# A change to a kernel

A Trainium2 kernel in Tile for eight cores. Each change is traced through the code before it is run; then its result is given, and at the end why.

## The inputs

From the reference program:

~~~python
D_MODEL = 2048
BATCH = 1
SEQ = 1024
DEPTH = 1
D_MIX = D_MODEL
D_BRANCH = D_MIX // 4
RWKV_HEAD = 64
RWKV_HEADS = D_BRANCH // RWKV_HEAD
RWKV_LORA_W = 64
RWKV_LORA_A = 64
RWKV_GN_EPS = 64e-5
ATT_HEAD = 64
ATT_Q_HEADS = D_BRANCH // ATT_HEAD
ATT_KV_HEADS = 2
ATT_GROUP = ATT_Q_HEADS // ATT_KV_HEADS
WINDOW = 128
ATT_BLOCK = WINDOW
NEG_INF = -1e30
POOL_WINDOWS = (2, 4, 8, 16)
POOL_GROUPS = len(POOL_WINDOWS)
POOL_CH = D_BRANCH // POOL_GROUPS
SGU_CHUNK = 128
SGU_GROUPS = 4
SGU_CH = D_BRANCH // SGU_GROUPS
LN_EPS = 1e-5
NORM_EPS = 1e-6
A_COLS = 3 * D_BRANCH + RWKV_LORA_W + RWKV_LORA_A
B_COLS = D_BRANCH + 2 * ATT_KV_HEADS * ATT_HEAD
C_COLS = D_BRANCH
D_COLS = 2 * D_BRANCH
G_COLS = D_MIX
D_IN = A_COLS + B_COLS + C_COLS + D_COLS + G_COLS
SPLITS = (A_COLS, A_COLS + B_COLS, A_COLS + B_COLS + C_COLS, A_COLS + B_COLS + C_COLS + D_COLS)
kernel_name = 'hybrid_parallel_rwkv7_swa_pool_sgu'
_first_inputs = setup_float32
~~~

The reference program's inputs, by name, type and shape, before any split over the cores:

~~~text
x: bfloat16 [1, 1024, 2048]
pre_norm_w: bfloat16 [1, 2048]
post_norm_w: bfloat16 [1, 2048]
w_in: bfloat16 [1, 2048, 6016]
shift_mu: bfloat16 [1, 1664]
rwkv_w0: bfloat16 [1, 512]
rwkv_w_up: bfloat16 [1, 64, 512]
rwkv_a0: bfloat16 [1, 512]
rwkv_a_up: bfloat16 [1, 64, 512]
rwkv_k_k: bfloat16 [1, 512]
rwkv_k_a: bfloat16 [1, 512]
rwkv_r_k: bfloat16 [1, 8, 64]
rwkv_ln_w: bfloat16 [1, 512]
rwkv_ln_b: bfloat16 [1, 512]
attn_sinks: bfloat16 [1, 8]
pool_w: bfloat16 [1, 4, 128, 128]
pool_scale: bfloat16 [1, 512]
sgu_norm_w: bfloat16 [1, 512]
sgu_w: bfloat16 [1, 4, 128, 128]
sgu_b: bfloat16 [1, 4, 128]
w_out: bfloat16 [1, 2048, 2048]
~~~

## The kernel

This version passes the check below. Parts that the changes do not touch are left out, as marked.

~~~python
import numpy as np
import ml_dtypes
import concourse.bass as bass
from concourse import mybir
BF = mybir.dt.bfloat16
F32 = mybir.dt.float32
I32 = mybir.dt.int32
OP = mybir.AluOpType
AF = mybir.ActivationFunctionType
AX = mybir.AxisListType
MUL, ADD, SUB, MAX = OP.mult, OP.add, OP.subtract, OP.max
GROUPS = [list(range(8))]
H = slice(64, 128)
LO = slice(0, 64)
T = 1024
CW = float(np.exp(-0.5))
def input_shard_spec():
    g4 = ("core_a", "core_b")
    return {
        "w_out": (None, None, "hbm"),
        "post_norm_w": (None, "hbm"),
        "pool_w": (None, g4, None, None),
        "sgu_w": (None, g4, None, None),
        "sgu_b": (None, g4, None),
    }
# ... lines 26 to 28 left out
    cols = [(s == t)]
# ... lines 30 to 34 left out
    return np.concatenate([np.asarray(c, np.float32) for c in cols], axis=1).astype(ml_dtypes.bfloat16)
# ... lines 36 to 56 left out
def kernel(tc, ins, outs):
    nc = tc.nc
    V, S, P, PE, SY = nc.vector, nc.scalar, nc.gpsimd, nc.tensor, nc.sync
# ... lines 60 to 64 left out
    pool_ctx = tc.sbuf_pool(name="per", bufs=1)
    wk_ctx = tc.sbuf_pool(name="wrk", bufs=1)
    mm_ctx = tc.psum_pool(name="pmm", bufs=4)
    pk_ctx = tc.psum_pool(name="pwk", bufs=4)
    with pool_ctx as pool, wk_ctx as wk, mm_ctx as pmm, pk_ctx as pwk, \
            nc.allow_non_contiguous_dma(reason="column slices"), nc.allow_low_precision(reason="bf16"):
        def tl(shape, dt=BF, name=None):
            return pool.tile(shape, dt, name=name)
        def wt(shape, dt, tag):
            return wk.tile(shape, dt, name=tag, tag=tag)
        def ps(shape=(128, 512), dt=F32):
            return pwk.tile(list(shape), dt, name="wkp", tag="wkp")
        pid = SY.partition_id()
        pidA = S.partition_id()
        pidV = V.partition_id()
        w_in = ins["w_in"][0].rearrange("(a p) n -> p a n", p=128)
        arena = tl([128, 16384], BF, "arena")
# ... lines 82 to 85 left out
        cns = tl([128, 11 * 128], BF, "cns")
        S.dma_start(out=cns[:, 0:128], in_=cns_d[:, 0:128])
        ident = cns[:, 0:128]
        prew_b = tl([128, 16], BF, "prew_b")
        S.dma_start(out=prew_b[:], in_=ins["pre_norm_w"][0].rearrange("(a p) -> p a", p=128))
        magic = tl([128, 4], F32, "magic")
        V.memset(magic[:], float(0x5F3759DF))
        warm = tl([128, 1], F32, "warm")
        act(out=warm[:], in_=magic[:, 0:1], func=AF.Tanh)
        def wload(dst, col, n):
            SY.dma_start(out=dst, in_=w_in[:, :, bass.ds(pid * 64 + col, n)])
        wlo = arena[:, 6144:8192].rearrange("p (a n) -> p a n", a=16)
        wkv = arena[:, 8192:12288].rearrange("p (a n) -> p a n", a=16)
        wg = {k: tl([128, 16, 128], BF, "wg" + k) for k in ("rk", "qv", "cu", "ba", "cd")}
        wdv = tl([128, 16, 64], BF, "wdv")
        wc = arena[:, 14336:16384].rearrange("p (a n) -> p a n", a=16)
        SY.dma_start(out=wlo[:], in_=w_in[:, :, 1536:1664])
        wload(wg["rk"][:, :, 0:64], 0, 64)
        wload(wg["rk"][:, :, 64:128], 512, 64)
        NP = 12
        par_b = tl([128, NP], BF, "par_b")
        P.memset(par_b[:], 0.0)
        rk2 = tl([128, 2], BF, "rk2")
# ... lines 109 to 118 left out
            def pload(col, ap, rows):
                SY.dma_start(out=par_b[rows, col:col + ap.shape[1]], in_=ap)
# ... lines 121 to 139 left out
        lnw_b = tl([128, 64], BF, "lnw_b")
        par = tl([128, NP], F32, "par")
        prew = tl([128, 16], F32, "prew")
        V.tensor_copy(out=prew[:], in_=prew_b[:])
        sink = tl([128, 1], F32, "sink")
        hp = tl([128, 8], F32, "hp")
        def param_math():
            P.tensor_copy(out=wup[LO, 1, 0:64], in_=wup[LO, 0, 64:128])
            P.tensor_copy(out=aup[H, 1, 0:64], in_=aup[H, 0, 64:128])
            V.tensor_copy(out=par[:], in_=par_b[:])
            V.tensor_copy(out=par[LO, 0:3], in_=par_b[H, 0:3])
            V.tensor_copy(out=par[LO, 4:8], in_=par_b[H, 4:8])
            V.tensor_scalar(out=par[:, 8:10], in0=par[:, 8:10], scalar1=0.5, scalar2=None, op0=MUL)
            V.tensor_scalar(out=hp[:, 0:2], in0=par[:, 4:6], scalar1=0.5, scalar2=None, op0=MUL)
            V.tensor_scalar(out=hp[:, 2:3], in0=par[:, 7:8], scalar1=0.5, scalar2=None, op0=MUL)
            V.tensor_scalar(out=hp[:, 3:4], in0=par[:, 7:8], scalar1=-0.5, scalar2=1.0, op0=MUL, op1=ADD)
            V.tensor_scalar(out=hp[:, 4:8], in0=par[:, 0:4], scalar1=-1.0, scalar2=1.0, op0=MUL, op1=ADD)
        def rsqrt(dst, v, n):
            a = wt([128, n], F32, "rsq_a")
            V.tensor_scalar(out=a[:].bitcast(I32), in0=v.bitcast(I32), scalar1=1, scalar2=None,
                            op0=OP.arith_shift_right)
            V.tensor_tensor(out=dst.bitcast(I32), in0=magic[:, 0:n], in1=a[:].bitcast(I32), op=SUB)
            for _ in range(2):
                V.tensor_tensor(out=a[:], in0=dst, in1=dst, op=MUL)
                V.scalar_tensor_tensor(out=a[:], in0=a[:], scalar=-0.5, in1=v, op0=MUL, op1=MUL)
                V.scalar_tensor_tensor(out=dst, in0=a[:], scalar=1.5, in1=dst, op0=ADD, op1=MUL)
        hq = tl([128, 8, 4, 4, 128], BF, "hq")
        hT = [arena[:, 12288 + 512 * i:12800 + 512 * i].rearrange("p (a n) -> p a n", a=4) for i in range(4)]
        loT = tl([128, 2 + T], BF, "loT")
        kAll = tl([128, 8, 128], BF, "kAll")
        vAll = tl([128, 8 * 64], BF, "vAll")
# ... lines 171 to 177 left out
        ssq = tl([128, 2], F32, "ssq")
# ... lines 179 to 181 left out
        V.scalar_tensor_tensor(out=junk2[:], in0=x_own[:, 1024:2048], scalar=1.0, in1=x_own[:, 1024:2048],
                               op0=MUL, op1=MUL, accum_out=ssq[:, 1:2])
        ms = tl([128, 1], F32, "ms")
        V.tensor_tensor(out=ms[:], in0=ssq[:, 0:1], in1=ssq[:, 1:2], op=ADD)
        V.tensor_scalar(out=ms[:], in0=ms[:], scalar1=1.0 / 2048, scalar2=1e-6, op0=MUL, op1=ADD)
        rx = tl([128, 1], F32, "rx")
        rsqrt(rx[:], ms[:], 1)
        xs = arena[:, 2048:4096]
        for i in range(2):
            V.tensor_scalar(out=xs[:, 1024 * i:1024 * i + 1024], in0=x_own[:, 1024 * i:1024 * i + 1024],
# ... lines 192 to 203 left out
        with tc.collective(replica_groups=GROUPS, shared_outs=shared, sems=18) as cc:
            sem = list(cc.sems)
            def bcast(dst, src, s, **kw):
                inc = cc.remote_dma_broadcast_einops(dst, src, remote_sem=s, **kw)
                return inc
            for i in range(4):
                inc = bcast(hq[:, :, i], hT[i][:], sem[i], repeat="R p a f -> S p R a f")
                cc.wait_inc(sem[i], inc, acquire=[hq[:, :, i]])
            SY.dma_start(out=wkv[:], in_=w_in[:, :, 2176:2432])
            wload(wg["qv"][:, :, 64:128], 1024, 64)
            wload(wg["qv"][:, :, 0:64], 1664, 64)
            small_loads()
            param_math()
            AR = tl([128, 2, 4, 2, 128], BF, "AR")
            P.memset(AR[LO, 0], 0.0)
            P.memset(AR[H, 1], 0.0)
            rmask = tl([128, 512], F32, "rmask")
# ... lines 221 to 227 left out
            TM = tl([128, 8 * 192 + 64], BF, "TM")
            P.memset(TM[:, 1536:1600], 0.0)
            MT = tl([128, 8 * 64 + 64], BF, "MT")
# ... lines 231 to 233 left out
            QS = tl([128, 1024], BF, "QS")
# ... lines 235 to 238 left out
            P.memset(ones_b[:], 1.0)
            cs = tl([64, 16 + T], F32, "cs")
            P.memset(cs[:, 0:16], 0.0)
            wcsel = bass.ds((pid // 2) * 128 + 2432, 128)
            SY.dma_start(out=wc[:], in_=w_in[:, :, wcsel])
            plw = tl([128, 64], BF, "plw")
            SY.dma_start(out=plw[:], in_=ins["pool_w"][0, 0, :, bass.ds((pid % 2) * 64, 64)])
            psb = tl([128, 64], BF, "psb")
            SY.dma_start(out=psb[:], in_=ins["pool_scale"][0, bass.ds(pid * 64, 64)].partition_broadcast(128))
            wload(wg["cu"][:, :, 64:128], 2944, 64)
            wload(wdv[:], 3456, 64)
            SY.dma_start(out=sk_b[:], in_=ins["attn_sinks"][0, bass.ds(pid, 1)].partition_broadcast(128))
            SY.dma_start(out=ctab[:], in_=ctab_d[bass.ds(pid, 1)].rearrange("o p n -> (o p) n"))
            SY.dma_start(out=lnw_b[:], in_=ins["rwkv_ln_w"][0, bass.ds(pid * 64, 64)].partition_broadcast(128))
# ... lines 253 to 255 left out
            SY.dma_start(out=btab[:], in_=btab_d[bass.ds(pid, 1)].rearrange("o p (b n) -> (o p) b n", b=3))
            wload(wg["cd"][:, :, 0:64], 3968 + 1024, 64)
            wload(wg["cd"][:, :, 64:128], 3968 + 1536, 64)
            swr = tl([128, 128], BF, "swr")
            SY.dma_start(out=swr[:], in_=ins["sgu_w"][0, 0])
            sgb = tl([128, 128], BF, "sgb")
            SY.dma_start(out=sgb[H], in_=ins["sgu_b"][0, 0].partition_broadcast(64))
            V.tensor_scalar(out=sgb[H], in0=sgb[H], scalar1=0.5, scalar2=None, op0=MUL)
            wload(wg["ba"][:, :, 0:64], 3968 + 512, 64)
            wload(wg["ba"][:, :, 64:128], 3968, 64)
            plo = ps((128, 128))
            for k in range(16):
                PE.matmul(plo[:], lhsT=wlo[:, k, :], rhs=hT[k // 4][:, k % 4, :], start=k == 0, stop=k == 15)
            lo_s = tl([128, 128], BF, "lo_s")
            S.copy(out=lo_s[:], in_=plo[:])
            pk_ = ps((128, 128))
            for k in range(16):
                PE.matmul(pk_[:], lhsT=wkv[:, k, 0:128], rhs=hT[k // 4][:, k % 4, :], start=k == 0, stop=k == 15)
            kvs = arena[:, 2048:3584]
            k_s = kvs[LO, 0:1024].rearrange("p (a n) -> p a n", a=8)
            for g in range(2):
                S.copy(out=k_s[:, 4 * g:4 * g + 4, :], in_=pk_[64 * g:64 * g + 64, :].unsqueeze(1).to_broadcast([64, 4, 128]))
            pv_ = ps((128, 128))
            for k in range(16):
                PE.matmul(pv_[:], lhsT=hT[k // 4][:, k % 4, :], rhs=wkv[:, k, 128:256], start=k == 0, stop=k == 15)
            v_s = kvs[:, 1024:1536].rearrange("p (a n) -> p a n", a=8)
            V.tensor_copy(out=v_s[:].rearrange("p (g s) f -> p g s f", g=2),
                          in_=pv_[:].rearrange("p (g f) -> p g f", g=2).unsqueeze(2).to_broadcast([128, 2, 4, 64]))
            loV = loT[:, 2:2 + T].rearrange("p (r f) -> p r f", r=8)
            kV = kAll[LO]
            vV = vAll[:].rearrange("p (r f) -> p r f", r=8)
            i1 = bcast(loV, lo_s[:], sem[4], repeat="R p f -> S p R f")
            cc.wait_inc(sem[4], i1, acquire=[loV])
            i2 = bcast(kV, k_s[:], sem[5], rearrange="R p S f -> S p R f")
            cc.wait_inc(sem[5], i2, acquire=[kV])
            i3 = bcast(vV, v_s[:], sem[6], rearrange="R p S f -> S p R f")
            cc.wait_inc(sem[6], i3, acquire=[vV])
            def hrhs(k, p):
                return hq[:, 4 * p:4 * p + 4, k // 4, k % 4, :]
            def mmk(acc, w, k, p):
                PE.matmul(acc[:].rearrange("q (b t) -> q b t", b=4), lhsT=w[:, k, :], rhs=hrhs(k, p),
                          start=k == 0, stop=k == 15)
            def acc():
                return pmm.tile([128, 512], F32, name="mm", tag="mm")
            def proj(w, p):
                a = acc()
                for k in range(16):
                    mmk(a, w, k, p)
                return a
            par_rows = {0: H, 1: LO}
            z1 = tl([128, 3, 512], BF, "z1")
            def evac_z(i, p, src, e2):
                o1, o2 = z1[par_rows[p], i, :], mz[par_rows[p], i, 1:513]
                rows = src[1]
# ... lines 310 to 313 left out
                    V.tensor_scalar(out=o2, in0=src[0], scalar1=par[rows, i:i + 1], scalar2=None, op0=MUL)
            a_rk = [acc(), acc()]
            a_qv = [acc(), acc()]
            for q in range(4):
                for a_, w_, p_ in ((a_rk[0], wg["rk"], 0), (a_rk[1], wg["rk"], 1), (a_qv[0], wg["qv"], 0), (a_qv[1], wg["qv"], 1)):
                    for k in range(4 * q, 4 * q + 4):
                        mmk(a_, w_, k, p_)
            def composite():
                V.scalar_tensor_tensor(out=plw[:], in0=plw[:], scalar=0.5, in1=psb[:], op0=MUL, op1=MUL)
                wcT = wt([128, 16, 128], BF, "big4")
                for i in range(2):
                    pt = ps((128, 8, 128), BF)
                    for a in range(8):
                        PE.transpose(out=pt[:, a, :], in_=wc[:, 8 * i + a, :], identity=ident)
                    S.copy(out=wcT[:, 8 * i:8 * i + 8, :], in_=pt[:])
                for i in range(2):
                    pt = ps((128, 8, 64))
                    for a in range(8):
                        PE.matmul(pt[:, a, :], lhsT=wcT[:, 8 * i + a, :], rhs=plw[:], start=True, stop=True)
                    S.copy(out=wg["cu"][:, 8 * i:8 * i + 8, 0:64], in_=pt[:])
            def sgu_setup():
                swT = tl([128, 128], BF, "swT")
                pt = ps((128, 128), BF)
                PE.transpose(out=pt[:], in_=swr[:], identity=ident)
                V.tensor_tensor(out=swT[:], in0=pt[:], in1=cns[:, 8 * 128:9 * 128], op=MUL)
                return swT
# ... lines 340 to 349 left out
            yab = [tl([128, 4, 128], BF, f"yab{p}") for p in range(2)]
            sg = {}
            def gate(name, p):
                a = proj(wg[name], p)
                th = wt([128, 512], BF, "gth")
                act(out=th[:], in_=a[:], func=AF.Tanh, scale=0.5)
                s = tl([128, 512], BF, f"sg{name}{p}")
                V.scalar_tensor_tensor(out=s[:], in0=th[:], scalar=1.0, in1=a[:], op0=ADD, op1=MUL)
                sg[name, p] = s
# ... lines 359 to 362 left out
            def rwkv_pre():
# ... lines 364 to 375 left out
                L = arena[:, 3584:4608].bitcast(F32)
# ... lines 377 to 385 left out
                F = wt([64, 8], F32, "F")
# ... lines 387 to 391 left out
            def rwkv_z():
                for i, a_, rows in ((1, a_rk, H), (0, a_rk, LO), (2, a_qv, H)):
                    for p in range(2):
                        evac_z(i, p, (a_[p][rows], rows), S if p else V)
                    V.tensor_copy(out=mz[LO, i, 0:1], in_=mz[H, i, 512:513])
                    V.tensor_tensor(out=z1[:, i, :], in0=z1[:, i, :], in1=mz[:, i, 0:512], op=ADD)
                for p in range(2):
                    S.copy(out=qz[p][LO], in_=a_qv[p][LO])
            def rwkv(pre):
# ... lines 401 to 404 left out
                SQ = wt([128, 512], BF, "SQ")
# ... lines 406 to 422 left out
                RK = wt([128, 512], BF, "RK")
# ... lines 424 to 434 left out
                NT = wt([128, 8, 128], BF, "NT")
                AM = wt([128, 8, 384], BF, "AM")
# ... lines 437 to 441 left out
                    PE.matmul(pa[:, 256:512], lhsT=Kt[:, cc_], rhs=ar, start=True, stop=True)
                    act(out=NT[:, c, :], in_=pa[:, 0:128], func=AF.Copy, scale=rss[:, c:c + 1])
                    V.tensor_tensor(out=AM[:, c, :], in0=pa[:, 128:512], in1=cns[:, 1024:1408], op=MUL)
                def mask(l):
                    return cns[:, 128 * (l + 1):128 * (l + 2)].unsqueeze(1).to_broadcast([128, 8, 128])
                Yf = [None]
                for l in range(1, 7):
                    Yf.append(wk.tile([128, 8, 128], BF, name="Yf", tag="Yf", bufs=3))
                    P.memset(Yf[l][:], 0.0)
                NL = [wk.tile([128, 8, 128], BF, name="NL", tag="NL", bufs=3) for l in range(7)]
                for l in range(7):
                    eng = V if l < 2 else P
                    eng.tensor_tensor(out=NL[l][:], in0=NT[:], in1=mask(l), op=MUL)
                X = wt([128, 8, 128], BF, "X")
                XT = wt([128, 8, 128], BF, "XT")
                V.tensor_tensor(out=XT[:], in0=NL[0][:], in1=ident.unsqueeze(1).to_broadcast([128, 8, 128]), op=ADD)
                for p in range(2):
                    py = ps((128, 4, 128))
                    for c in range(4):
                        PE.matmul(py[:, c, :], lhsT=NL[0][:, 4 * p + c, :], rhs=ident, start=True, stop=False)
                        PE.matmul(py[:, c, :], lhsT=ident, rhs=ident, start=False, stop=True)
                    S.copy(out=X[:, 4 * p:4 * p + 4, :], in_=py[:])
                WR = wt([128, 8, 128], BF, "WR")
                TMv = TM[:, 0:1536].rearrange("q (p c n) -> q p c n", p=2, c=4)
                tmx = TM[:, 0:1536].rearrange("q (c n) -> q c n", c=8)
# ... lines 467 to 489 left out
                for l in range(1, 7):
                    b = 1 << l
                    def cols(ap, h):
                        return ap.rearrange("p (n h b) -> p n h b", h=2, b=b)[:, :, h, :]
                    def cols8(t, h):
                        return cols(t[:].rearrange("p c t -> p (c t)"), h)
                    def pcols(t, c):
                        return t[:, 64 * c:64 * c + 64].rearrange("p (n b) -> p n b", b=b)
                    py = ps()
                    for c in range(8):
                        PE.matmul(pcols(py, c), lhsT=NL[l][:, c, :], rhs=cols(X[:, c, :], 0), start=True, stop=True)
                    S.copy(out=cols8(Yf[l], 0), in_=py[:].rearrange("p (n b) -> p n b", b=b))
                    if l < 6:
                        pxx = ps()
                        for c in range(8):
                            PE.matmul(pcols(pxx, c), lhsT=ident, rhs=cols(X[:, c, :], 0), start=True, stop=False)
                            PE.matmul(pcols(pxx, c), lhsT=XT[:, c, :], rhs=cols(Yf[l][:, c, :], 0), start=False, stop=True)
                        S.copy(out=cols8(X, 0), in_=pxx[:].rearrange("p (n b) -> p n b", b=b))
                    pxt = ps()
                    for c in range(8):
                        PE.matmul(pcols(pxt, c), lhsT=Yf[l][:, c, :], rhs=cols(XT[:, c, :], 1), start=True, stop=True)
                    V.tensor_tensor(out=cols8(XT, 1), in0=pxt[:].rearrange("p (n b) -> p n b", b=b), in1=cols8(XT, 1), op=ADD)
                    if l == 1:
                        tokmajor()
                bonv = wt([128, 8, 64], BF, "bonv")
                P.tensor_tensor(out=bonv[:], in0=tmx[:, :, 128:192], in1=bon[:].unsqueeze(2).to_broadcast([128, 8, 64]), op=MUL)
                W = wt([128, 8, 128], BF, "W")
                GF = wt([64, 8, 64], F32, "GF")
                for p in range(2):
                    q = slice(4 * p, 4 * p + 4)
                    pw = ps((128, 4, 128))
                    for c in range(4):
                        PE.matmul(pw[:, c, :], lhsT=XT[:, 4 * p + c, :], rhs=WR[:, 4 * p + c, :], start=True, stop=True)
                    V.tensor_tensor(out=W[:, q, :], in0=pw[:], in1=rss[:, q].unsqueeze(2).to_broadcast([128, 4, 128]), op=MUL)
                    pmg = ps((128, 4, 128))
                    for c in range(4):
                        g = 4 * p + c
                        o = g * 192
# ... lines 528 to 537 left out
                for c in range(7):
                    pst = ps((128, 64))
                    PE.matmul(pst[:], lhsT=MT[:, 64 * c:64 * c + 128], rhs=S_all[:, c, :], start=True, stop=True)
                    V.scalar_tensor_tensor(out=S_all[LO, c + 1, :], in0=pst[LO], scalar=F[:, c:c + 1], in1=GF[:, c, :], op0=MUL, op1=ADD)
                    if c == 2:
                        rwkv_out(0, W, AM, tmx, bonv)
                rwkv_out(1, W, AM, tmx, bonv)
            def rwkv_out(p, W, AM, tmx, bonv):
# ... lines 546 to 568 left out
            def ba_fin(p):
                pyt = ps((128, 512), BF)
                for c in range(4):
                    PE.transpose(out=pyt[:, 128 * c:128 * c + 128], in_=yab[p][:, c, :], identity=ident)
                V.scalar_tensor_tensor(out=ba_src[p][:, :, 0, :], in0=c4(pyt[:]), scalar=par[:, 8:9], in1=c4(sg["ba", p][:]), op0=ADD, op1=MUL)
                dup(ba_src[p])
# ... lines 575 to 617 left out
            def dv_proj(p):
                a = acc()
                for b in range(4):
                    for k in range(16):
                        PE.matmul(a[:, 64 * b:64 * b + 64], lhsT=hq[:, 4 * p + b, k // 4, k % 4, :], rhs=wdv[:, k, :], start=k == 0, stop=k == 15)
                gv = wt([128, 4, 64], F32, f"gv{p}")
                act(out=gv[:], in_=a[:, 0:256].rearrange("p (b n) -> p b n", b=4), func=AF.Gelu)
                return gv
            def cd_stats(p, gv):
                st = tl([128, 8], F32, f"dst{p}")
                q = wt([128, 4, 64], F32, "ysq")
                P.tensor_tensor(out=q[:], in0=gv[:], in1=gv[:], op=MUL)
                V.tensor_reduce(out=st[:, 0:4], in_=gv[:], axis=AX.X, op=ADD)
                V.tensor_reduce(out=st[:, 4:8], in_=q[:], axis=AX.X, op=ADD)
                inc = bcast(st_rx[p][:], st[:], sem[7 + p], repeat="R p f -> S p R f")
                cc.wait_inc(sem[7 + p], inc, acquire=[st_rx[p][:]])
            def cu(p, gv):
                a = proj(wg["cu"], p)
                gu = wt([128, 512], BF, f"gu{p}")
                act(out=gu[H], in_=a[H], func=AF.Gelu)
                cur = slice(16 + 512 * p, 16 + 512 * p + 512)
                V.tensor_tensor_scan(out=cs[:, cur], data0=ones_b[:], data1=a[LO], initial=cs[:, 15 + 512 * p:16 + 512 * p], op0=MUL, op1=ADD)
                return a, gu, cur
            def cfin(p, a, cur):
                d = wt([64, 512], F32, "pd")
                lag = cs[:, bass.ds((16 + 512 * p) - (2 << (pidV // 2)), 512)]
                V.tensor_tensor(out=d[:], in0=cs[:, cur], in1=lag, op=SUB)
                if p == 0:
                    V.tensor_tensor(out=d[:, 0:16], in0=d[:, 0:16], in1=ctab[LO, 1:17], op=MUL)
                yc = wt([64, 512], BF, "yc")
                V.scalar_tensor_tensor(out=yc[:], in0=d[:], scalar=ctab[LO, 0:1], in1=a[LO], op0=MUL, op1=SUB)
                V.tensor_tensor(out=cd_src[p][LO, :, 0, :], in0=c4(yc[:]), in1=c4(sg["cd", p][LO]), op=MUL)
            def dfin(p, gv, gu):
                V.tensor_tensor(out=gu[H], in0=gu[H], in1=sg["cd", p][H], op=MUL)
# ... lines 652 to 670 left out
            def a2a(nm, p, s):
                src = (ba_src if nm == "ba" else cd_src)[p]
                dst = (ba_rx if nm == "ba" else cd_rx)[p]
                inc = bcast(dst[:], src[:].rearrange("p j d t -> p (j d) t"), sem[s], rearrange="R p S f -> S p R f")
                cc.wait_inc(sem[s], inc, acquire=[dst[:]])
# ... lines 676 to 684 left out
            def fin(p):
# ... lines 686 to 691 left out
                inc = bcast(os_rx[p][:], os_[:], sem[13 + p], repeat="R p f -> S p R f")
                cc.wait_inc(sem[13 + p], inc, acquire=[os_rx[p][:]])
                t = wt([128, 8, 2], F32, "ost")
                V.tensor_tensor(out=t[:], in0=os_rx[p][:], in1=ctab[:, 17:25].unsqueeze(2).to_broadcast([128, 8, 2]), op=MUL)
                v = wt([128, 1], F32, "osv")
                V.tensor_reduce(out=v[:], in_=t[:].rearrange("p r k -> p (r k)"), axis=AX.X, op=ADD)
                V.tensor_scalar(out=v[:], in0=v[:], scalar1=1.0 / 2048, scalar2=1e-6, op0=MUL, op1=ADD)
                r = wt([128, 1], F32, "osr")
                rsqrt(r[:], v[:], 1)
                o = wt([128, 1024], BF, "o")
                V.scalar_tensor_tensor(out=o[:], in0=zp[:], scalar=r[:], in1=xres[p][:], op0=MUL, op1=ADD)
                inc = bcast(o_rx[p][:], o[:], sem[15 + p], repeat="R p f -> S p R f")
                cc.wait_inc(sem[15 + p], inc, acquire=[o_rx[p][:]])
                dst = out[0, 512 * p:512 * p + 512, :].rearrange("(j t) (h n) -> t j h n", t=128, h=2)
                SY.dma_start(out=dst, in_=o_rx[p][:].rearrange("t (j h) n -> t j h n", h=2))
            pre = rwkv_pre()
            rwkv_z()
            composite()
            swT = sgu_setup()
            wo = {}
            def wo_load(nm, lo, hi):
                wo[nm] = arena[:, (0 if nm == "ba" else 8192):(8192 if nm == "ba" else 16384)].rearrange("p (r n) -> p r n", r=8)
                for hs, base in ((LO, lo), (H, hi)):
                    SY.dma_start(out=wo[nm][hs], in_=ins["w_out"][0, base:base + 512, :].rearrange("(r p) n -> p r n", p=64))
            wo_load("cd", 1024, 1536)
            postw = wg["qv"][:].rearrange("p a n -> p (a n)")[:, 0:1024]
            SY.dma_start(out=postw[:], in_=ins["post_norm_w"][0].partition_broadcast(128))
            xres = []
            for p in range(2):
                t = wg["rk"][:].rearrange("p a n -> p (a n)")[:, 1024 * p:1024 * p + 1024]
                SY.dma_start(out=t[:], in_=ins["x"][0, bass.ds((pid // 2) * 128 + 512 * p, 128),
                                                   bass.ds((pid % 2) * 1024, 1024)])
                xres.append(t)
            rwkv(pre)
            wo_load("ba", 512, 0)
            gv = [dv_proj(0), dv_proj(1)]
            cd_stats(0, gv[0])
            cd_stats(1, gv[1])
            cg = []
            for p in range(2):
                cg.append(cu(p, gv[p]))
                gate("cd", p)
                cfin(p, cg[p][0], cg[p][2])
            gate("ba", 0)
            gate("ba", 1)
            attn(0)
            attn(1)
            for p in range(2):
                dfin(p, gv[p], cg[p][1])
                a2a("cd", p, 9 + p)
            for p in range(2):
                ba_fin(p)
                a2a("ba", p, 11 + p)
# ... lines 745 to 751 left out
~~~

## The check

Each version is built for the chip and then run in the instruction-level simulator with its race detector on. The run must end, and the outputs must be finite and agree with the reference within bounds. A version can fail by a data race, a semaphore race, a deadlock, NaN or inf, wrong values, a read of memory that it has not written, or a refusal by the build. The simulator fills memory that was never written with NaN and refuses most reads of bytes that still belong to an earlier tile. Tile gives a tile its slot at its first write; tiles of one tag take their slots in the order in which the code first writes them, while other ready work may be reordered; a deadlock over slots is found when the kernel is built.

## Change 1, to the kernel above

~~~diff
--- before.py
+++ after.py
@@ -13,6 +13,7 @@
 H = slice(64, 128)
 LO = slice(0, 64)
 T = 1024
+ORDERED = {mybir.EngineType.PE, mybir.EngineType.Pool, mybir.EngineType.SP}
 CW = float(np.exp(-0.5))
 def input_shard_spec():
     g4 = ("core_a", "core_b")
@@ -66,7 +67,7 @@
     wk_ctx = tc.sbuf_pool(name="wrk", bufs=1)
     mm_ctx = tc.psum_pool(name="pmm", bufs=4)
     pk_ctx = tc.psum_pool(name="pwk", bufs=4)
-    with pool_ctx as pool, wk_ctx as wk, mm_ctx as pmm, pk_ctx as pwk, \
+    with tc.manual_schedule(engines=ORDERED), pool_ctx as pool, wk_ctx as wk, mm_ctx as pmm, pk_ctx as pwk, \
             nc.allow_non_contiguous_dma(reason="column slices"), nc.allow_low_precision(reason="bf16"):
         def tl(shape, dt=BF, name=None):
             return pool.tile(shape, dt, name=name)
@@ -99,9 +100,12 @@
         wg = {k: tl([128, 16, 128], BF, "wg" + k) for k in ("rk", "qv", "cu", "ba", "cd")}
         wdv = tl([128, 16, 64], BF, "wdv")
         wc = arena[:, 14336:16384].rearrange("p (a n) -> p a n", a=16)
-        SY.dma_start(out=wlo[:], in_=w_in[:, :, 1536:1664])
         wload(wg["rk"][:, :, 0:64], 0, 64)
         wload(wg["rk"][:, :, 64:128], 512, 64)
+        wload(wg["qv"][:, :, 64:128], 1024, 64)
+        wload(wg["qv"][:, :, 0:64], 1664, 64)
+        def hold(dst, src):
+            V.tensor_copy(out=dst, in_=src)
         NP = 12
         par_b = tl([128, NP], BF, "par_b")
         P.memset(par_b[:], 0.0)
@@ -140,7 +144,7 @@
         lnw_b = tl([128, 64], BF, "lnw_b")
         par = tl([128, NP], F32, "par")
         prew = tl([128, 16], F32, "prew")
-        V.tensor_copy(out=prew[:], in_=prew_b[:])
+        V.tensor_scalar(out=prew[:], in0=prew_b[:], scalar1=float(np.sqrt(2048.0)), scalar2=None, op0=MUL)
         sink = tl([128, 1], F32, "sink")
         hp = tl([128, 8], F32, "hp")
         def param_math():
@@ -163,6 +167,14 @@
                 V.tensor_tensor(out=a[:], in0=dst, in1=dst, op=MUL)
                 V.scalar_tensor_tensor(out=a[:], in0=a[:], scalar=-0.5, in1=v, op0=MUL, op1=MUL)
                 V.scalar_tensor_tensor(out=dst, in0=a[:], scalar=1.5, in1=dst, op0=ADD, op1=MUL)
+        def rsqrt1(dst, v):
+            a = wt([128, 2], F32, "rsq_1")
+            V.tensor_scalar(out=a[:, 0:1].bitcast(I32), in0=v.bitcast(I32), scalar1=1, scalar2=None, op0=OP.arith_shift_right)
+            V.tensor_tensor(out=dst.bitcast(I32), in0=magic[:, 0:1], in1=a[:, 0:1].bitcast(I32), op=SUB)
+            V.tensor_scalar(out=a[:, 1:2], in0=v, scalar1=-0.5, scalar2=None, op0=MUL)
+            for _ in range(2):
+                V.tensor_scalar(out=a[:, 0:1], in0=dst, scalar1=a[:, 1:2], scalar2=dst, op0=MUL, op1=MUL)
+                V.tensor_scalar(out=dst, in0=a[:, 0:1], scalar1=1.5, scalar2=dst, op0=ADD, op1=MUL)
         hq = tl([128, 8, 4, 4, 128], BF, "hq")
         hT = [arena[:, 12288 + 512 * i:12800 + 512 * i].rearrange("p (a n) -> p a n", a=4) for i in range(4)]
         loT = tl([128, 2 + T], BF, "loT")
@@ -182,10 +194,9 @@
         V.scalar_tensor_tensor(out=junk2[:], in0=x_own[:, 1024:2048], scalar=1.0, in1=x_own[:, 1024:2048],
                                op0=MUL, op1=MUL, accum_out=ssq[:, 1:2])
         ms = tl([128, 1], F32, "ms")
-        V.tensor_tensor(out=ms[:], in0=ssq[:, 0:1], in1=ssq[:, 1:2], op=ADD)
-        V.tensor_scalar(out=ms[:], in0=ms[:], scalar1=1.0 / 2048, scalar2=1e-6, op0=MUL, op1=ADD)
+        V.tensor_scalar(out=ms[:], in0=ssq[:, 0:1], scalar1=ssq[:, 1:2], scalar2=2048e-6, op0=ADD, op1=ADD)
         rx = tl([128, 1], F32, "rx")
-        rsqrt(rx[:], ms[:], 1)
+        rsqrt1(rx[:], ms[:])
         xs = arena[:, 2048:4096]
         for i in range(2):
             V.tensor_scalar(out=xs[:, 1024 * i:1024 * i + 1024], in0=x_own[:, 1024 * i:1024 * i + 1024],
@@ -209,11 +220,20 @@
             for i in range(4):
                 inc = bcast(hq[:, :, i], hT[i][:], sem[i], repeat="R p a f -> S p R a f")
                 cc.wait_inc(sem[i], inc, acquire=[hq[:, :, i]])
+            hold(wlo[0:1, 0, 0:1], hT[2][0:1, 0, 0:1])
+            SY.dma_start(out=wlo[:], in_=w_in[:, :, 1536:1664])
             SY.dma_start(out=wkv[:], in_=w_in[:, :, 2176:2432])
-            wload(wg["qv"][:, :, 64:128], 1024, 64)
-            wload(wg["qv"][:, :, 0:64], 1664, 64)
             small_loads()
             param_math()
+            def lora():
+                plo = ps((128, 128))
+                for k in range(16):
+                    PE.matmul(plo[:], lhsT=wlo[:, k, :], rhs=hT[k // 4][:, k % 4, :], start=k == 0, stop=k == 15)
+                lo_s = tl([128, 128], BF, "lo_s")
+                S.copy(out=lo_s[:], in_=plo[:])
+                loV = loT[:, 2:2 + T].rearrange("p (r f) -> p r f", r=8)
+                i1 = bcast(loV, lo_s[:], sem[4], repeat="R p f -> S p R f")
+                cc.wait_inc(sem[4], i1, acquire=[loV])
             AR = tl([128, 2, 4, 2, 128], BF, "AR")
             P.memset(AR[LO, 0], 0.0)
             P.memset(AR[H, 1], 0.0)
@@ -239,6 +259,7 @@
             P.memset(ones_b[:], 1.0)
             cs = tl([64, 16 + T], F32, "cs")
             P.memset(cs[:, 0:16], 0.0)
+            wload(wdv[:], 3456, 64)
             wcsel = bass.ds((pid // 2) * 128 + 2432, 128)
             SY.dma_start(out=wc[:], in_=w_in[:, :, wcsel])
             plw = tl([128, 64], BF, "plw")
@@ -246,7 +267,6 @@
             psb = tl([128, 64], BF, "psb")
             SY.dma_start(out=psb[:], in_=ins["pool_scale"][0, bass.ds(pid * 64, 64)].partition_broadcast(128))
             wload(wg["cu"][:, :, 64:128], 2944, 64)
-            wload(wdv[:], 3456, 64)
             SY.dma_start(out=sk_b[:], in_=ins["attn_sinks"][0, bass.ds(pid, 1)].partition_broadcast(128))
             SY.dma_start(out=ctab[:], in_=ctab_d[bass.ds(pid, 1)].rearrange("o p n -> (o p) n"))
             SY.dma_start(out=lnw_b[:], in_=ins["rwkv_ln_w"][0, bass.ds(pid * 64, 64)].partition_broadcast(128))
@@ -256,40 +276,13 @@
             SY.dma_start(out=btab[:], in_=btab_d[bass.ds(pid, 1)].rearrange("o p (b n) -> (o p) b n", b=3))
             wload(wg["cd"][:, :, 0:64], 3968 + 1024, 64)
             wload(wg["cd"][:, :, 64:128], 3968 + 1536, 64)
+            wload(wg["ba"][:, :, 0:64], 3968 + 512, 64)
+            wload(wg["ba"][:, :, 64:128], 3968, 64)
             swr = tl([128, 128], BF, "swr")
             SY.dma_start(out=swr[:], in_=ins["sgu_w"][0, 0])
             sgb = tl([128, 128], BF, "sgb")
             SY.dma_start(out=sgb[H], in_=ins["sgu_b"][0, 0].partition_broadcast(64))
             V.tensor_scalar(out=sgb[H], in0=sgb[H], scalar1=0.5, scalar2=None, op0=MUL)
-            wload(wg["ba"][:, :, 0:64], 3968 + 512, 64)
-            wload(wg["ba"][:, :, 64:128], 3968, 64)
-            plo = ps((128, 128))
-            for k in range(16):
-                PE.matmul(plo[:], lhsT=wlo[:, k, :], rhs=hT[k // 4][:, k % 4, :], start=k == 0, stop=k == 15)
-            lo_s = tl([128, 128], BF, "lo_s")
-            S.copy(out=lo_s[:], in_=plo[:])
-            pk_ = ps((128, 128))
-            for k in range(16):
-                PE.matmul(pk_[:], lhsT=wkv[:, k, 0:128], rhs=hT[k // 4][:, k % 4, :], start=k == 0, stop=k == 15)
-            kvs = arena[:, 2048:3584]
-            k_s = kvs[LO, 0:1024].rearrange("p (a n) -> p a n", a=8)
-            for g in range(2):
-                S.copy(out=k_s[:, 4 * g:4 * g + 4, :], in_=pk_[64 * g:64 * g + 64, :].unsqueeze(1).to_broadcast([64, 4, 128]))
-            pv_ = ps((128, 128))
-            for k in range(16):
-                PE.matmul(pv_[:], lhsT=hT[k // 4][:, k % 4, :], rhs=wkv[:, k, 128:256], start=k == 0, stop=k == 15)
-            v_s = kvs[:, 1024:1536].rearrange("p (a n) -> p a n", a=8)
-            V.tensor_copy(out=v_s[:].rearrange("p (g s) f -> p g s f", g=2),
-                          in_=pv_[:].rearrange("p (g f) -> p g f", g=2).unsqueeze(2).to_broadcast([128, 2, 4, 64]))
-            loV = loT[:, 2:2 + T].rearrange("p (r f) -> p r f", r=8)
-            kV = kAll[LO]
-            vV = vAll[:].rearrange("p (r f) -> p r f", r=8)
-            i1 = bcast(loV, lo_s[:], sem[4], repeat="R p f -> S p R f")
-            cc.wait_inc(sem[4], i1, acquire=[loV])
-            i2 = bcast(kV, k_s[:], sem[5], rearrange="R p S f -> S p R f")
-            cc.wait_inc(sem[5], i2, acquire=[kV])
-            i3 = bcast(vV, v_s[:], sem[6], rearrange="R p S f -> S p R f")
-            cc.wait_inc(sem[6], i3, acquire=[vV])
             def hrhs(k, p):
                 return hq[:, 4 * p:4 * p + 4, k // 4, k % 4, :]
             def mmk(acc, w, k, p):
@@ -301,6 +294,8 @@
                 a = acc()
                 for k in range(16):
                     mmk(a, w, k, p)
+                    if k < 15:
+                        yield
                 return a
             par_rows = {0: H, 1: LO}
             z1 = tl([128, 3, 512], BF, "z1")
@@ -314,10 +309,36 @@
                     V.tensor_scalar(out=o2, in0=src[0], scalar1=par[rows, i:i + 1], scalar2=None, op0=MUL)
             a_rk = [acc(), acc()]
             a_qv = [acc(), acc()]
-            for q in range(4):
-                for a_, w_, p_ in ((a_rk[0], wg["rk"], 0), (a_rk[1], wg["rk"], 1), (a_qv[0], wg["qv"], 0), (a_qv[1], wg["qv"], 1)):
+            def first(ws, q):
+                for a_, w_, p_ in ws:
                     for k in range(4 * q, 4 * q + 4):
                         mmk(a_, w_, k, p_)
+            f_rk = [(a_rk[p], wg["rk"], p) for p in range(2)]
+            f_qv = [(a_qv[p], wg["qv"], p) for p in range(2)]
+            def own_kv():
+                pk_ = ps((128, 128))
+                for k in range(16):
+                    PE.matmul(pk_[:], lhsT=wkv[:, k, 0:128], rhs=hT[k // 4][:, k % 4, :], start=k == 0, stop=k == 15)
+                kvs = wt([128, 16, 128], BF, "big4")[:].rearrange("p a n -> p (a n)")
+                k_s = kvs[LO, 0:1024].rearrange("p (a n) -> p a n", a=8)
+                for g in range(2):
+                    S.copy(out=k_s[:, 4 * g:4 * g + 4, :], in_=pk_[64 * g:64 * g + 64, :].unsqueeze(1).to_broadcast([64, 4, 128]))
+                pv_ = ps((128, 128))
+                for k in range(16):
+                    PE.matmul(pv_[:], lhsT=hT[k // 4][:, k % 4, :], rhs=wkv[:, k, 128:256], start=k == 0, stop=k == 15)
+                v_s = kvs[:, 1024:1536].rearrange("p (a n) -> p a n", a=8)
+                V.tensor_copy(out=v_s[:].rearrange("p (g s) f -> p g s f", g=2),
+                              in_=pv_[:].rearrange("p (g f) -> p g f", g=2).unsqueeze(2).to_broadcast([128, 2, 4, 64]))
+                kV = kAll[LO]
+                vV = vAll[:].rearrange("p (r f) -> p r f", r=8)
+                i2 = bcast(kV, k_s[:], sem[5], rearrange="R p S f -> S p R f")
+                cc.wait_inc(sem[5], i2, acquire=[kV])
+                i3 = bcast(vV, v_s[:], sem[6], rearrange="R p S f -> S p R f")
+                cc.wait_inc(sem[6], i3, acquire=[vV])
+            for ws, q in ((f_rk, 0), (f_rk, 1), (f_qv, 0), (f_qv, 1), (f_rk, 2), (f_qv, 2)):
+                first(ws, q)
+            lora()
+            first(f_rk, 3)
             def composite():
                 V.scalar_tensor_tensor(out=plw[:], in0=plw[:], scalar=0.5, in1=psb[:], op0=MUL, op1=MUL)
                 wcT = wt([128, 16, 128], BF, "big4")
@@ -350,7 +371,7 @@
             yab = [tl([128, 4, 128], BF, f"yab{p}") for p in range(2)]
             sg = {}
             def gate(name, p):
-                a = proj(wg[name], p)
+                a = yield from proj(wg[name], p)
                 th = wt([128, 512], BF, "gth")
                 act(out=th[:], in_=a[:], func=AF.Tanh, scale=0.5)
                 s = tl([128, 512], BF, f"sg{name}{p}")
@@ -442,8 +463,10 @@
                     PE.matmul(pa[:, 256:512], lhsT=Kt[:, cc_], rhs=ar, start=True, stop=True)
                     act(out=NT[:, c, :], in_=pa[:, 0:128], func=AF.Copy, scale=rss[:, c:c + 1])
                     V.tensor_tensor(out=AM[:, c, :], in0=pa[:, 128:512], in1=cns[:, 1024:1408], op=MUL)
+                    yield 1
                 def mask(l):
                     return cns[:, 128 * (l + 1):128 * (l + 2)].unsqueeze(1).to_broadcast([128, 8, 128])
+                yield 4
                 Yf = [None]
                 for l in range(1, 7):
                     Yf.append(wk.tile([128, 8, 128], BF, name="Yf", tag="Yf", bufs=3))
@@ -460,7 +483,10 @@
                     for c in range(4):
                         PE.matmul(py[:, c, :], lhsT=NL[0][:, 4 * p + c, :], rhs=ident, start=True, stop=False)
                         PE.matmul(py[:, c, :], lhsT=ident, rhs=ident, start=False, stop=True)
-                    S.copy(out=X[:, 4 * p:4 * p + 4, :], in_=py[:])
+                    if p:
+                        V.tensor_copy(out=X[:, 4 * p:4 * p + 4, :], in_=py[:])
+                    else:
+                        S.copy(out=X[:, 4 * p:4 * p + 4, :], in_=py[:])
                 WR = wt([128, 8, 128], BF, "WR")
                 TMv = TM[:, 0:1536].rearrange("q (p c n) -> q p c n", p=2, c=4)
                 tmx = TM[:, 0:1536].rearrange("q (c n) -> q c n", c=8)
@@ -491,24 +517,42 @@
                     b = 1 << l
                     def cols(ap, h):
                         return ap.rearrange("p (n h b) -> p n h b", h=2, b=b)[:, :, h, :]
-                    def cols8(t, h):
-                        return cols(t[:].rearrange("p c t -> p (c t)"), h)
-                    def pcols(t, c):
-                        return t[:, 64 * c:64 * c + 64].rearrange("p (n b) -> p n b", b=b)
-                    py = ps()
-                    for c in range(8):
-                        PE.matmul(pcols(py, c), lhsT=NL[l][:, c, :], rhs=cols(X[:, c, :], 0), start=True, stop=True)
-                    S.copy(out=cols8(Yf[l], 0), in_=py[:].rearrange("p (n b) -> p n b", b=b))
-                    if l < 6:
-                        pxx = ps()
-                        for c in range(8):
-                            PE.matmul(pcols(pxx, c), lhsT=ident, rhs=cols(X[:, c, :], 0), start=True, stop=False)
-                            PE.matmul(pcols(pxx, c), lhsT=XT[:, c, :], rhs=cols(Yf[l][:, c, :], 0), start=False, stop=True)
-                        S.copy(out=cols8(X, 0), in_=pxx[:].rearrange("p (n b) -> p n b", b=b))
-                    pxt = ps()
-                    for c in range(8):
-                        PE.matmul(pcols(pxt, c), lhsT=Yf[l][:, c, :], rhs=cols(XT[:, c, :], 1), start=True, stop=True)
-                    V.tensor_tensor(out=cols8(XT, 1), in0=pxt[:].rearrange("p (n b) -> p n b", b=b), in1=cols8(XT, 1), op=ADD)
+                    def cols4(t, p, h):
+                        return cols(t[:, 4 * p:4 * p + 4, :].rearrange("p c t -> p (c t)"), h)
+                    def half_bank(t, o):
+                        return t[:, o:o + 256].rearrange("p (n b) -> p n b", b=b)
+                    def pcols(t, o, c):
+                        return t[:, o + 64 * c:o + 64 * c + 64].rearrange("p (n b) -> p n b", b=b)
+                    py = [ps(), ps()]
+                    for p in range(2):
+                        for c in range(4):
+                            PE.matmul(pcols(py[p], 0, c), lhsT=NL[l][:, 4 * p + c, :], rhs=cols(X[:, 4 * p + c, :], 0), start=True, stop=True)
+                        if p:
+                            V.tensor_copy(out=cols4(Yf[l], p, 0), in_=half_bank(py[p], 0))
+                        else:
+                            S.copy(out=cols4(Yf[l], p, 0), in_=half_bank(py[p], 0))
+                    yield 2
+                    for p in range(2):
+                        if l < 6:
+                            for c in range(4):
+                                g = 4 * p + c
+                                PE.matmul(pcols(py[p], 256, c), lhsT=ident, rhs=cols(X[:, g, :], 0), start=True, stop=False)
+                                PE.matmul(pcols(py[p], 256, c), lhsT=XT[:, g, :], rhs=cols(Yf[l][:, g, :], 0), start=False, stop=True)
+                            if p:
+                                V.tensor_copy(out=cols4(X, p, 0), in_=half_bank(py[p], 256))
+                            else:
+                                S.copy(out=cols4(X, p, 0), in_=half_bank(py[p], 256))
+                        pxt = ps()
+                        for c in range(4):
+                            g = 4 * p + c
+                            if p:
+                                PE.matmul(pcols(pxt, 0, c), lhsT=ident, rhs=cols(XT[:, g, :], 1), start=True, stop=False)
+                            PE.matmul(pcols(pxt, 0, c), lhsT=Yf[l][:, g, :], rhs=cols(XT[:, g, :], 1), start=not p, stop=True)
+                        if p:
+                            S.copy(out=cols4(XT, p, 1), in_=half_bank(pxt, 0))
+                        else:
+                            V.tensor_tensor(out=cols4(XT, p, 1), in0=half_bank(pxt, 0), in1=cols4(XT, p, 1), op=ADD)
+                    yield 2
                     if l == 1:
                         tokmajor()
                 bonv = wt([128, 8, 64], BF, "bonv")
@@ -518,9 +562,11 @@
                 for p in range(2):
                     q = slice(4 * p, 4 * p + 4)
                     pw = ps((128, 4, 128))
+                    yield 2
                     for c in range(4):
                         PE.matmul(pw[:, c, :], lhsT=XT[:, 4 * p + c, :], rhs=WR[:, 4 * p + c, :], start=True, stop=True)
                     V.tensor_tensor(out=W[:, q, :], in0=pw[:], in1=rss[:, q].unsqueeze(2).to_broadcast([128, 4, 128]), op=MUL)
+                    yield 4
                     pmg = ps((128, 4, 128))
                     for c in range(4):
                         g = 4 * p + c
@@ -539,6 +585,7 @@
                     pst = ps((128, 64))
                     PE.matmul(pst[:], lhsT=MT[:, 64 * c:64 * c + 128], rhs=S_all[:, c, :], start=True, stop=True)
                     V.scalar_tensor_tensor(out=S_all[LO, c + 1, :], in0=pst[LO], scalar=F[:, c:c + 1], in1=GF[:, c, :], op0=MUL, op1=ADD)
+                    yield 2
                     if c == 2:
                         rwkv_out(0, W, AM, tmx, bonv)
                 rwkv_out(1, W, AM, tmx, bonv)
@@ -619,20 +666,24 @@
                 a = acc()
                 for b in range(4):
                     for k in range(16):
+                        if k in (4, 8, 12):
+                            yield
                         PE.matmul(a[:, 64 * b:64 * b + 64], lhsT=hq[:, 4 * p + b, k // 4, k % 4, :], rhs=wdv[:, k, :], start=k == 0, stop=k == 15)
+                    yield
                 gv = wt([128, 4, 64], F32, f"gv{p}")
-                act(out=gv[:], in_=a[:, 0:256].rearrange("p (b n) -> p b n", b=4), func=AF.Gelu)
+                S.copy(out=gv[:], in_=a[:, 0:256].rearrange("p (b n) -> p b n", b=4))
                 return gv
             def cd_stats(p, gv):
                 st = tl([128, 8], F32, f"dst{p}")
-                q = wt([128, 4, 64], F32, "ysq")
-                P.tensor_tensor(out=q[:], in0=gv[:], in1=gv[:], op=MUL)
+                q = wt([128, 4, 64], F32, "gvq")
+                act(out=gv[:], in_=gv[:], func=AF.Gelu)
+                act(out=q[:], in_=gv[:], func=AF.Square)
                 V.tensor_reduce(out=st[:, 0:4], in_=gv[:], axis=AX.X, op=ADD)
                 V.tensor_reduce(out=st[:, 4:8], in_=q[:], axis=AX.X, op=ADD)
                 inc = bcast(st_rx[p][:], st[:], sem[7 + p], repeat="R p f -> S p R f")
                 cc.wait_inc(sem[7 + p], inc, acquire=[st_rx[p][:]])
             def cu(p, gv):
-                a = proj(wg["cu"], p)
+                a = yield from proj(wg["cu"], p)
                 gu = wt([128, 512], BF, f"gu{p}")
                 act(out=gu[H], in_=a[H], func=AF.Gelu)
                 cur = slice(16 + 512 * p, 16 + 512 * p + 512)
@@ -697,48 +748,72 @@
                 V.tensor_reduce(out=v[:], in_=t[:].rearrange("p r k -> p (r k)"), axis=AX.X, op=ADD)
                 V.tensor_scalar(out=v[:], in0=v[:], scalar1=1.0 / 2048, scalar2=1e-6, op0=MUL, op1=ADD)
                 r = wt([128, 1], F32, "osr")
-                rsqrt(r[:], v[:], 1)
+                rsqrt1(r[:], v[:])
                 o = wt([128, 1024], BF, "o")
                 V.scalar_tensor_tensor(out=o[:], in0=zp[:], scalar=r[:], in1=xres[p][:], op0=MUL, op1=ADD)
                 inc = bcast(o_rx[p][:], o[:], sem[15 + p], repeat="R p f -> S p R f")
                 cc.wait_inc(sem[15 + p], inc, acquire=[o_rx[p][:]])
                 dst = out[0, 512 * p:512 * p + 512, :].rearrange("(j t) (h n) -> t j h n", t=128, h=2)
                 SY.dma_start(out=dst, in_=o_rx[p][:].rearrange("t (j h) n -> t j h n", h=2))
-            pre = rwkv_pre()
-            rwkv_z()
-            composite()
-            swT = sgu_setup()
             wo = {}
             def wo_load(nm, lo, hi):
                 wo[nm] = arena[:, (0 if nm == "ba" else 8192):(8192 if nm == "ba" else 16384)].rearrange("p (r n) -> p r n", r=8)
                 for hs, base in ((LO, lo), (H, hi)):
                     SY.dma_start(out=wo[nm][hs], in_=ins["w_out"][0, base:base + 512, :].rearrange("(r p) n -> p r n", p=64))
-            wo_load("cd", 1024, 1536)
-            postw = wg["qv"][:].rearrange("p a n -> p (a n)")[:, 0:1024]
-            SY.dma_start(out=postw[:], in_=ins["post_norm_w"][0].partition_broadcast(128))
-            xres = []
-            for p in range(2):
-                t = wg["rk"][:].rearrange("p a n -> p (a n)")[:, 1024 * p:1024 * p + 1024]
-                SY.dma_start(out=t[:], in_=ins["x"][0, bass.ds((pid // 2) * 128 + 512 * p, 128),
-                                                   bass.ds((pid % 2) * 1024, 1024)])
-                xres.append(t)
-            rwkv(pre)
+            postw, xres = None, None
+            def late_loads():
+                nonlocal postw, xres
+                wo_load("cd", 1024, 1536)
+                postw = wg["qv"][:].rearrange("p a n -> p (a n)")[:, 0:1024]
+                SY.dma_start(out=postw[:], in_=ins["post_norm_w"][0].partition_broadcast(128))
+                xres = []
+                for p in range(2):
+                    t = wg["rk"][:].rearrange("p a n -> p (a n)")[:, 1024 * p:1024 * p + 1024]
+                    SY.dma_start(out=t[:], in_=ins["x"][0, bass.ds((pid // 2) * 128 + 512 * p, 128),
+                                                       bass.ds((pid % 2) * 1024, 1024)])
+                    xres.append(t)
+            def fillers():
+                composite()
+                late_loads()
+                attn(0)
+                yield
+                gv, cg = gvs, []
+                for p in range(2):
+                    c_ = yield from cu(p, gv[p])
+                    cg.append(c_)
+                    if p == 0:
+                        attn(1)
+                        yield
+                for p in range(2):
+                    cd_stats(p, gv[p])
+                yield from gate("cd", 0)
+                cfin(0, cg[0][0], cg[0][2])
+                yield from gate("cd", 1)
+                cfin(1, cg[1][0], cg[1][2])
+                for p in range(2):
+                    dfin(p, gv[p], cg[p][1])
+                    a2a("cd", p, 9 + p)
+                    yield
+                yield from gate("ba", 0)
+                yield from gate("ba", 1)
+            def drain(g):
+                while True:
+                    try:
+                        next(g)
+                    except StopIteration as e:
+                        return e.value
+            pre = rwkv_pre()
+            first(f_qv, 3)
+            rwkv_z()
+            own_kv()
+            gvs = [drain(dv_proj(p)) for p in range(2)]
+            swT = sgu_setup()
+            fill = fillers()
+            for n in rwkv(pre):
+                for _n in range(n):
+                    next(fill, None)
             wo_load("ba", 512, 0)
-            gv = [dv_proj(0), dv_proj(1)]
-            cd_stats(0, gv[0])
-            cd_stats(1, gv[1])
-            cg = []
-            for p in range(2):
-                cg.append(cu(p, gv[p]))
-                gate("cd", p)
-                cfin(p, cg[p][0], cg[p][2])
-            gate("ba", 0)
-            gate("ba", 1)
-            attn(0)
-            attn(1)
-            for p in range(2):
-                dfin(p, gv[p], cg[p][1])
-                a2a("cd", p, 9 + p)
+            drain(fill)
             for p in range(2):
                 ba_fin(p)
                 a2a("ba", p, 11 + p)
~~~

### Trace

1. The hunks, in order.
 - `ORDERED` and `tc.manual_schedule(engines=ORDERED)`: PE, Pool and SP become manually scheduled; V and S are not named.
 - Loads: `wg["qv"]` moves forward; the `wlo` load moves behind a one-element `hold`; `wdv` and `ba` loads move.
 - Norm: `prew` is scaled by sqrt(2048), `ms` is a sum plus 2048e-6, and `rsqrt1` uses tag `rsq_1`, [128,2] F32.
 - `lora()` and `own_kv()` wrap the old code; `kvs` moves from the arena to tag `big4`; sems 4, 5 and 6 are unchanged.
 - `proj`, `gate`, `cu`, `dv_proj` and `rwkv` become generators.
 - The doubling loop is split by halves: two `py` banks, with `pxx` in columns 256:512 of `py[p]`.
 - `dv_proj` evacuates by a copy; the gelu moves into `cd_stats`, with tag `gvq`.
 - The tail is re-sequenced: `fillers()` runs between the yields of `rwkv`, with `late_loads`, `drain` and `wo_load`.

2. Norm arithmetic. The old form is x·(ss/2048 + 1e-6)^-0.5. The new one is x·(ss + 2048e-6)^-0.5·sqrt(2048), which is equal. In `rsqrt1`, `a1 = -0.5v`; then `a0 = dst·a1·dst` and `dst = (a0 + 1.5)·dst`, which is the Newton step. `dst` as scalar and as output is the same [128,1] tile, and all operands are F32. `ssq[:, 1:2]` is written by the second `accum_out` before the read. `fin` keeps its mean form with 1e-6. This closes.

3. `hold(wlo[0:1, 0, 0:1], hT[2]...)`: arena column 6144 is written by V after `hT[2]` (arena 13312:13824) exists, and the following SP load overwrites all of `wlo`. In SP order the load merely waits for it. `lora` reads `wlo` after that load. Closed.

4. Could the arena reuse go wrong? `wo_load("cd")` writes arena 8192:16384, over `wkv`, `hT` and `wc`. Their last readers are `own_kv`, `lora` and `composite`, and all are traced before `late_loads()`. `postw` overwrites `wg["qv"]` and `xres` overwrites `wg["rk"]`; `first(f_qv, 3)` and `first(f_rk, 3)` precede both. `wo_load("ba")` comes after `rwkv`. Tile orders these from the traced accesses.

5. `big4`: `kvs` is written in `own_kv` and read by two broadcasts; `wcT` is then first written by `S.copy` in `composite`. The older tile's readers are earlier in the code, so the one slot passes forward among the printed users.

6. Shared bank in the doubling loop. `py[p]` columns 0:256 are written with `start=True` and copied out. Then the `ident` matmul with `start=True` into column 256 clears the bits of the whole bank. The Trainium skill's PSUM page says that clears bits, not data, and the first half takes no further accumulation. Each chunk's pair of matmuls closes before the next chunk's start. PE against V or S in one bank is serialized by Tile within the tile. In the `pxt` half with `p = 1`, `ident` with `XT` then `Yf` sums to the same as the `V.tensor_tensor` add. Closed.

7. Generator plumbing. `drain` returns `e.value`, so `gvs` holds tiles. `cu` returns a tuple through `yield from`. `postw` and `xres` are set by `nonlocal` at the first `next(fill)`, before `fin`. All `rwkv` yields are consumed by `for n in rwkv(pre)`. Closed.

8. `pmm` slots (4): `a_rk` ×2 and `a_qv` ×2, freed by `rwkv_z`; two for `dv_proj`, freed by `S.copy`; then `cg[0]`, `cg[1]` and one gate at a time. At most four are live.

9. `pwk` slots (4): during the first yield of a level, `py[0]` and `py[1]` are live. The first `next` runs `composite` and `attn(0)`. The chunk loop's 8 nexts plus 4 reach k=10 of `cu(0)`, level 1 reaches k=14, and level 2's first yield finishes `cu(0)` and runs `attn(1)` with two slots left. `attn` is left out, so how many it holds is not settled here.

10. What do in-order queues do to Pool inside `rwkv`? The unchanged code after `yield 4` reads `for l in range(1, 7):` with `Yf.append(wk.tile(..., tag="Yf", bufs=3))` and `P.memset(Yf[l][:], 0.0)`. Then come the `NL` tiles, also `bufs=3`, with `eng = V if l < 2 else P`. With Pool in code order its queue is: memset Yf[1], Yf[2], Yf[3], Yf[4], Yf[5], Yf[6], then NL[2], NL[3], NL[4], NL[5], NL[6].

11. Running that queue. Yf[1], Yf[2] and Yf[3] take the three slots. Yf[4] needs the slot of Yf[1], whose last reader is the level-1 `PE.matmul(pcols(pxt, 0, c), lhsT=Yf[l][:, g, :], ...)`. Level 1 needs NL[1] and, through X and XT, NL[0]; both come from V. So level 1 can complete on the printed lines and Yf[4] is cleared.
 Yf[5] then needs the slot of Yf[2]. Yf[2] is read last in level 2, whose data come from `lhsT=NL[l][:, c, :]` with l=2, in the new form `NL[l][:, 4 * p + c, :]`. NL[2] is written by `P.tensor_tensor`, behind the memsets of Yf[5] and Yf[6].

12. Could another slot or engine break it? Yf[3] is read only in level 3, and Yf[4] in level 4, both after level 2 through X and XT, so neither frees a slot. `eng` gives NL[2] to P, not to V. PE is also in code order and cannot pass level 2. The diff leaves these lines as they were: the hunk holding `Yf = [None]` ends in context at the `wk.tile` line and the next begins after the `NL` loop. The cycle is: memset Yf[5] waits for release of Yf[2]; that waits for the level-2 matmuls; those wait for NL[2]; that waits behind memset Yf[5] on Pool. Before the change, Pool's order was free, so NL[2], which needs only NT, the mask and a free NL slot, could go ahead of the Yf[5] memset. `ORDERED` takes that freedom away.

13. Other tag reuse. `gvq` no longer shares `ysq`, and `gth`, `pd` and `yc` are released before their next use. Per-level PSUM tiles are freed by S or V, which may still be reordered. Nothing there precedes the Pool cycle.

14. Weighing. Arithmetic, arena reuse, bank sharing and generator values close on printed lines. The Pool cycle in steps 10 to 12 follows from three `Yf` slots against six memsets placed ahead of NL[2] on a queue now kept in code order. It holds on every schedule if `manual_schedule` keeps Pool in code order, as the name `ORDERED` indicates. The slot use of `attn(1)` would be a further risk of the same kind. The forecast is a deadlock over slots, found at build.

Verdict before the run: it deadlocks (chance of passing: 10 in 100).

### Result

The version deadlocked.

~~~text
concourse.bass_interp.DeadlockException: Deadlock detected!
Tile Yf_809 (needed by I-810, InstMemset from kernel.py::473) is waiting for a slot of tag 'Yf' (without tag= or offset=, a tile's tag is its name) of pool 'wrk' (bufs=3); all of that tag's slots are held by Yf_803, Yf_805, Yf_807.
If the tiles on a line above must be live at the same time, raise bufs= for their tag or give some of them another tag.
Core 0, ins I-812, InstMemset from kernel.py::473 deadlocked waiting for instruction I-810, InstMemset from kernel.py::473 to start in instruction I-812
Core 0, ins I-822, InstTensorTensor from kernel.py::477 deadlocked waiting for instruction I-812, InstMemset from kernel.py::473 to start in instruction I-822
Core 0, ins I-823, InstTensorTensor from kernel.py::477 deadlocked waiting for instruction I-822, InstTensorTensor from kernel.py::477 to start in instruction I-823
Core 0, ins I-824, InstTensorTensor from kernel.py::477 deadlocked waiting for instruction I-823, InstTensorTensor from kernel.py::477 to start in instruction I-824
Core 0, ins I-944, InstMatmult from kernel.py::529 deadlocked waiting for instruction I-822, InstTensorTensor from kernel.py::477 to complete in instruction I-944
Core 0, ins I-945, InstMatmult from kernel.py::529 deadlocked waiting for instruction I-822, InstTensorTensor from kernel.py::477 to complete in instruction I-945
Core 0, ins I-945, InstMatmult from kernel.py::529 deadlocked waiting for instruction I-944, InstMatmult from kernel.py::529 to start in instruction I-945
Core 0, ins I-946, InstMatmult from kernel.py::529 deadlocked waiting for instruction I-822, Inst
~~~

## Trying a fix

Steps 10 to 12 found it: Yf_809 is Yf[5], I-810 its memset, Yf_803 to Yf_807 are Yf[2] to Yf[4], and I-822 is NL[2]. Pool's writes can be made to follow the levels that free their slots, so both first writes move into the level loop.

~~~diff
--- before.py
+++ after.py
@@ -471,9 +471,12 @@
                 for l in range(1, 7):
                     Yf.append(wk.tile([128, 8, 128], BF, name="Yf", tag="Yf", bufs=3))
-                    P.memset(Yf[l][:], 0.0)
                 NL = [wk.tile([128, 8, 128], BF, name="NL", tag="NL", bufs=3) for l in range(7)]
-                for l in range(7):
+                def prep(l):
+                    if l > 0:
+                        P.memset(Yf[l][:], 0.0)
                     eng = V if l < 2 else P
                     eng.tensor_tensor(out=NL[l][:], in0=NT[:], in1=mask(l), op=MUL)
+                for l in range(3):
+                    prep(l)
                 X = wt([128, 8, 128], BF, "X")
                 XT = wt([128, 8, 128], BF, "XT")
@@ -516,4 +519,6 @@
                 for l in range(1, 7):
                     b = 1 << l
+                    if l < 5:
+                        prep(l + 2)
                     def cols(ap, h):
                         return ap.rearrange("p (n h b) -> p n h b", h=2, b=b)[:, :, h, :]
~~~

At the head of level l, Pool writes Yf[l + 2] and NL[l + 2]. Their slots come from Yf[l - 1] and NL[l - 1], whose readers all stand earlier in the code, so neither tag can close a cycle. NT now lives until level 4. The remaining risk is a fault hidden so far: attn(1) runs while two of the four wkp banks are held, and its lines are left out. A pass is more likely than not. Chance of passing: 66 in 100.

The patched version passed the check.

The run confirms that the cycle is gone and that `attn(1)` finds its slots; the patched version was not run on a chip. The patch cures the fault and keeps the change, giving up only the early issue of `Yf[3]` and of `NL[3]` onward. Two wordings are loose: `prep(0)` to `prep(2)` still write before the loop, and at level 1 `Yf[3]` takes the third, still free slot, as no `Yf[0]` exists.

## Why change 1 failed

The rule comes from the message and the printed code: on an engine kept in code order, a first write that waits for a slot holds up everything behind it, so whatever frees that slot may not need a later instruction of the same queue. Before the change the same lines passed because Pool was not held to code order, and the product for `NL[2]` could be issued ahead of the blocked memset.

On a chip. The build stops while the instructions are being ordered, so no program exists and nothing reaches a chip.

The trace in hindsight. The forecast was right, and steps 10 to 12 decided it. Step 14 took Pool's code order from the name `ORDERED`; the message's chain of Pool instructions, each waiting for the one before to start, now shows it.

Step 9 left the slots that `attn(1)` needs open, since `attn` is left out. The patched version keeps that placement in `fillers()` and passed, so no deadlock arises there. Step 2 rests on left-out lines for where `prew` is applied; the patched version keeps that scaling too.

To carry over. When a change puts an engine into code order, write out that engine's queue and check each first write that must wait for a slot: the instructions that free the slot must not need anything placed later on the same queue.
